# Even mixer: regrouped per-head PE tile order, and head state and table loads issued one head earlier

A Trainium2 kernel in raw Bass, reviewed for correctness before it was run.

## The reference

~~~python
import math
import jax, jax.numpy as jnp
from jax import lax
import numpy as np
D_MODEL = 1024
BATCH = 1
SEQ = 1024
DEPTH = 2
DEC_BATCH = 8
DEC_SEQ = 8
PAST_LEN = 8192
PAGE_SIZE = 128
N_EVEN = (DEPTH + 1) // 2
N_ODD = DEPTH // 2
H_RET = 4
DK_RET = 128
DV_RET = 128
ROPE_BASE = 10000.0
H_HG = 4
DK_HG = 128
DV_HG = 128
IN_EVEN = 2 * H_RET * DK_RET + 2 * H_RET * DV_RET + 2 * H_HG * DK_HG + 2 * H_HG * DV_HG
MIX_EVEN = H_RET * DV_RET + H_HG * DV_HG
H_SSD = 16
P_SSD = 64
N_SSD = 128
G_SSD = 2
D_INNER = H_SSD * P_SSD
CONV_W = 4
CONV_DIM = D_INNER + 2 * G_SSD * N_SSD
S5_GS = 16
S5_WIDTH = D_MODEL // 2
S5_G = S5_WIDTH // S5_GS
S5_P = 64
IN_ODD = D_INNER + CONV_DIM + H_SSD + S5_WIDTH
MIX_ODD = D_INNER + S5_WIDTH
D_FF = 4 * D_MODEL
CHUNK = 128
CHUNK_VEC = 64
EPS = 1e-6
kernel_name = 'hybrid_retention_hgrn2_ssd_s5_decode_step'
def _rmsnorm(x, w):
    xf = x.astype(jnp.float32)
    y = xf * lax.rsqrt(jnp.mean(xf * xf, axis=-1, keepdims=True) + EPS)
    return (y * w.astype(jnp.float32)).astype(x.dtype)
def _split(x, sizes):
    out, start = [], 0
    for s in sizes:
        out.append(x[..., start:start + s])
        start += s
    return out
def _rope(x, pos):
    half = x.shape[-1] // 2
    inv_freq = ROPE_BASE ** (-jnp.arange(half, dtype=jnp.float32) / half)
    ang = pos[:, None] * inv_freq[None, :]
    cos = jnp.cos(ang)[None, :, None, :]
    sin = jnp.sin(ang)[None, :, None, :]
    x1, x2 = x[..., :half], x[..., half:]
    return jnp.concatenate([x1 * cos - x2 * sin, x1 * sin + x2 * cos], axis=-1)
def _pick_chunk(t, c):
    return c if t % c == 0 else t
def _to_chunks(a, c):
    b, t = a.shape[:2]
    return jnp.moveaxis(a.reshape((b, t // c, c) + a.shape[2:]), 1, 0)
def _from_chunks(a):
    n, b, c = a.shape[:3]
    return jnp.moveaxis(a, 0, 1).reshape((b, n * c) + a.shape[3:])
def _scalar_decay_recurrence(q, k, v, log_a, s0, chunk):
    c = _pick_chunk(q.shape[1], chunk)
    causal = jnp.tril(jnp.ones((c, c), dtype=bool))
    def step(s, blk):
        qc, kc, vc, lc = blk
        cum = jnp.cumsum(lc, axis=1)
        diff = cum[:, :, None, :] - cum[:, None, :, :]
        decay = jnp.exp(jnp.where(causal[None, :, :, None], diff, -jnp.inf))
        scores = jnp.einsum('bthn,bshn->btsh', qc, kc) * decay
        o = (jnp.einsum('btsh,bshp->bthp', scores, vc)
             + jnp.einsum('bthn,bhnp->bthp', qc, s) * jnp.exp(cum)[..., None])
        to_end = jnp.exp(cum[:, -1:, :] - cum)
        s_new = (s * jnp.exp(cum[:, -1, :])[:, :, None, None]
                 + jnp.einsum('bshn,bshp->bhnp', kc * to_end[..., None], vc))
        return s_new, o
    blocks = (_to_chunks(q, c), _to_chunks(k, c), _to_chunks(v, c), _to_chunks(log_a, c))
    s_t, o = lax.scan(step, s0, blocks)
    return _from_chunks(o), s_t
def _vector_decay_recurrence(q, k, v, log_f, s0, chunk):
    c = _pick_chunk(q.shape[1], chunk)
    causal = jnp.tril(jnp.ones((c, c), dtype=bool))
    def step(s, blk):
        qc, kc, vc, lc = blk
        cum = jnp.cumsum(lc, axis=1)
        diff = cum[:, :, None] - cum[:, None]
        decay = jnp.exp(jnp.where(causal[None, :, :, None, None], diff, -jnp.inf))
        scores = jnp.einsum('btshk,bshk->btsh', qc[:, :, None] * decay, kc)
        o = (jnp.einsum('btsh,bshv->bthv', scores, vc)
             + jnp.einsum('bthk,bhkv->bthv', qc * jnp.exp(cum), s))
        s_new = (s * jnp.exp(cum[:, -1])[..., None]
                 + jnp.einsum('bshk,bshv->bhkv', kc * jnp.exp(cum[:, -1:] - cum), vc))
        return s_new, o
    blocks = (_to_chunks(q, c), _to_chunks(k, c), _to_chunks(v, c), _to_chunks(log_f, c))
    s_t, o = lax.scan(step, s0, blocks)
    return _from_chunks(o), s_t
def _linear_combine(e1, e2):
    a1, b1 = e1
    a2, b2 = e2
    return a1 * a2, a2 * b1 + b2
def _s5(u, h0_re, h0_im, lam_re, lam_im, log_step, b_re, b_im, c_re, c_im, d):
    f32 = jnp.float32
    lam = lax.complex(lam_re.astype(f32), lam_im.astype(f32))
    dt = jnp.exp(log_step.astype(f32))[:, None]
    lam_bar = jnp.exp(lam * dt)
    b_bar = ((lam_bar - 1.0) / lam)[..., None] * lax.complex(b_re.astype(f32), b_im.astype(f32))
    bu = jnp.einsum('btgc,gpc->btgp', u.astype(jnp.complex64), b_bar)
    h0 = lax.complex(h0_re.astype(f32), h0_im.astype(f32))
    bu = bu.at[:, 0].add(lam_bar * h0)
    a = jnp.broadcast_to(lam_bar, bu.shape)
    _, hs = lax.associative_scan(_linear_combine, (a, bu), axis=1)
    c = lax.complex(c_re.astype(f32), c_im.astype(f32))
    y = jnp.einsum('btgp,gcp->btgc', hs, c).real + d.astype(f32).reshape(S5_G, S5_GS) * u
    h_last = hs[:, -1]
    return y, h_last.real, h_last.imag
def _even_mixer(h, pos, s_ret, s_hg, w_in, w_out, ret_norm_w, hg_norm_w, lb):
    f32 = jnp.float32
    bsz, t, _ = h.shape
    proj = jnp.einsum('btd,de->bte', h, w_in)
    q_r, k_r, v_r, g_r, q_h, f_h, i_h, g_h = _split(
        proj, [H_RET * DK_RET] * 2 + [H_RET * DV_RET] * 2 + [H_HG * DK_HG] * 2 + [H_HG * DV_HG] * 2)
    q_r = _rope(q_r.astype(f32).reshape(bsz, t, H_RET, DK_RET), pos)
    k_r = _rope(k_r.astype(f32).reshape(bsz, t, H_RET, DK_RET), pos) * (DK_RET ** -0.5)
    v_r = v_r.astype(f32).reshape(bsz, t, H_RET, DV_RET)
    log_gamma = jnp.log1p(-jnp.exp2(-5.0 - jnp.arange(H_RET, dtype=f32)))
    o_r, s_ret_new = _scalar_decay_recurrence(
        q_r, k_r, v_r, jnp.broadcast_to(log_gamma, (bsz, t, H_RET)), s_ret.astype(f32), CHUNK)
    mu = jnp.mean(o_r, axis=-1, keepdims=True)
    var = jnp.mean(jnp.square(o_r - mu), axis=-1, keepdims=True)
    o_r = (o_r - mu) * lax.rsqrt(var + EPS) * ret_norm_w.astype(f32)
    o_r = o_r.reshape(bsz, t, H_RET * DV_RET) * jax.nn.silu(g_r.astype(f32))
    f = lb + (1.0 - lb) * jax.nn.sigmoid(f_h.astype(f32))
    f = f.reshape(bsz, t, H_HG, DK_HG)
    q_h = q_h.astype(f32).reshape(bsz, t, H_HG, DK_HG)
    i_h = i_h.astype(f32).reshape(bsz, t, H_HG, DV_HG)
    o_h, s_hg_new = _vector_decay_recurrence(q_h, 1.0 - f, i_h, jnp.log(f), s_hg.astype(f32), CHUNK_VEC)
    o_h = o_h * lax.rsqrt(jnp.mean(o_h * o_h, axis=-1, keepdims=True) + EPS) * hg_norm_w.astype(f32)
    o_h = o_h.reshape(bsz, t, H_HG * DV_HG) * jax.nn.silu(g_h.astype(f32))
    mix = jnp.concatenate([o_r, o_h], axis=-1).astype(h.dtype)
    out = jnp.einsum('bte,ed->btd', mix, w_out)
    return out, s_ret_new.astype(s_ret.dtype), s_hg_new.astype(s_hg.dtype)
def _odd_mixer(h, s_ssm, s_conv, s_re, s_im, w_in, w_out, conv_w, conv_b, dt_bias, a_log, d_ssm,
               ssm_norm_w, lam_re, lam_im, log_step, b_re, b_im, c_re, c_im, s5_d, w_glu, b_glu):
    f32 = jnp.float32
    bsz, t, _ = h.shape
    proj = jnp.einsum('btd,de->bte', h, w_in)
    z, xbc, dt, u = _split(proj, [D_INNER, CONV_DIM, H_SSD, S5_WIDTH])
    xbc_in = jnp.concatenate([s_conv.astype(f32), xbc.astype(f32)], axis=1)
    conv = lax.conv_general_dilated(
        xbc_in, conv_w.astype(f32)[:, None, :], window_strides=(1,), padding='VALID',
        dimension_numbers=('NWC', 'WIO', 'NWC'), feature_group_count=CONV_DIM)
    conv_new = xbc_in[:, -(CONV_W - 1):]
    xbc = jax.nn.silu(conv + conv_b.astype(f32))
    xs, bm, cm = _split(xbc, [D_INNER, G_SSD * N_SSD, G_SSD * N_SSD])
    xs = xs.reshape(bsz, t, H_SSD, P_SSD)
    bm = jnp.repeat(bm.reshape(bsz, t, G_SSD, N_SSD), H_SSD // G_SSD, axis=2)
    cm = jnp.repeat(cm.reshape(bsz, t, G_SSD, N_SSD), H_SSD // G_SSD, axis=2)
    dt = jax.nn.softplus(dt.astype(f32) + dt_bias.astype(f32))
    a = -jnp.exp(a_log.astype(f32))
    y, s_ssm_new = _scalar_decay_recurrence(cm, bm, xs * dt[..., None], dt * a, s_ssm.astype(f32), CHUNK)
    y = y + d_ssm.astype(f32)[:, None] * xs
    y = y.reshape(bsz, t, D_INNER) * jax.nn.silu(z.astype(f32))
    yg = y.reshape(bsz, t, G_SSD, D_INNER // G_SSD)
    yg = yg * lax.rsqrt(jnp.mean(yg * yg, axis=-1, keepdims=True) + EPS)
    y = yg.reshape(bsz, t, D_INNER) * ssm_norm_w.astype(f32)
    yd, re_new, im_new = _s5(u.astype(f32).reshape(bsz, t, S5_G, S5_GS), s_re, s_im, lam_re, lam_im,
                             log_step, b_re, b_im, c_re, c_im, s5_d)
    g = jax.nn.gelu(yd.reshape(bsz, t, S5_WIDTH))
    yd = g * jax.nn.sigmoid(jnp.einsum('bte,ef->btf', g, w_glu.astype(f32)) + b_glu.astype(f32))
    mix = jnp.concatenate([y, yd], axis=-1).astype(h.dtype)
    out = jnp.einsum('bte,ed->btd', mix, w_out)
    return (out, s_ssm_new.astype(s_ssm.dtype), conv_new.astype(s_conv.dtype),
            re_new.astype(s_re.dtype), im_new.astype(s_im.dtype))
def _ffn(h, w_up, w_down):
    return jnp.einsum('btf,fd->btd', jnp.square(jax.nn.relu(jnp.einsum('btd,df->btf', h, w_up))), w_down)
def _forward(x, pos_offset, s_ret, s_hg, s_ssm, s_conv, s_re, s_im, p):
    t = x.shape[1]
    pos = jnp.arange(pos_offset, pos_offset + t, dtype=jnp.float32)
    lb_all = jnp.cumsum(jax.nn.softmax(p['hgrn_lower_bounds'].astype(jnp.float32), axis=0), axis=0)
    ret_l, hg_l, ssm_l, conv_l, re_l, im_l = [], [], [], [], [], []
    h = x
    for layer in range(DEPTH):
        i = layer // 2
        hn = _rmsnorm(h, p['norm_mix_pre'][layer])
        if layer % 2 == 0:
            mix, sr, sh = _even_mixer(hn, pos, s_ret[i], s_hg[i], p['w_in_even'][i], p['w_out_even'][i],
                                      p['ret_norm_w'][i], p['hgrn_norm_w'][i], lb_all[i])
            ret_l.append(sr)
            hg_l.append(sh)
        else:
            mix, ss, sc, sre, sim = _odd_mixer(
                hn, s_ssm[i], s_conv[i], s_re[i], s_im[i], p['w_in_odd'][i], p['w_out_odd'][i],
                p['conv_w'][i], p['conv_b'][i], p['dt_bias'][i], p['a_log'][i], p['d_ssm'][i],
                p['ssm_norm_w'][i], p['s5_lam_re'][i], p['s5_lam_im'][i], p['s5_log_step'][i],
                p['s5_b_re'][i], p['s5_b_im'][i], p['s5_c_re'][i], p['s5_c_im'][i], p['s5_d'][i],
                p['w_glu'][i], p['b_glu'][i])
            ssm_l.append(ss)
            conv_l.append(sc)
            re_l.append(sre)
            im_l.append(sim)
        h = h + _rmsnorm(mix, p['norm_mix_post'][layer])
        ff = _ffn(_rmsnorm(h, p['norm_ffn_pre'][layer]), p['w_ffn_up'][layer], p['w_ffn_down'][layer])
        h = h + _rmsnorm(ff, p['norm_ffn_post'][layer])
    return (h, jnp.stack(ret_l), jnp.stack(hg_l), jnp.stack(ssm_l), jnp.stack(conv_l),
            jnp.stack(re_l), jnp.stack(im_l))
def setup_inputs(seed: int = 0) -> dict:
    key = jax.random.key(seed)
    ks = iter(jax.random.split(key, 48))
    f32 = jnp.float32
    def nrm(shape, scale):
        return jax.random.normal(next(ks), shape, f32) * scale
    def unif(shape, lo, hi):
        return jax.random.uniform(next(ks), shape, f32, lo, hi)
    dt0 = jnp.exp(unif((N_ODD, H_SSD), math.log(1e-3), math.log(1e-1)))
    return {
        'x_prompt': nrm((BATCH, SEQ, D_MODEL), 1.0),
        'x_sample': nrm((DEC_BATCH, DEC_SEQ, D_MODEL), 1.0),
        'state_ret': nrm((N_EVEN, DEC_BATCH, H_RET, DK_RET, DV_RET), 0.5),
        'state_hgrn': nrm((N_EVEN, DEC_BATCH, H_HG, DK_HG, DV_HG), 0.5),
        'state_ssm': nrm((N_ODD, DEC_BATCH, H_SSD, N_SSD, P_SSD), 0.5),
        'state_conv': nrm((N_ODD, DEC_BATCH, CONV_W - 1, CONV_DIM), 1.0),
        'state_s5_re': nrm((N_ODD, DEC_BATCH, S5_G, S5_P), 0.5),
        'state_s5_im': nrm((N_ODD, DEC_BATCH, S5_G, S5_P), 0.5),
        'norm_mix_pre': 1.0 + nrm((DEPTH, D_MODEL), 0.05),
        'norm_mix_post': 1.0 + nrm((DEPTH, D_MODEL), 0.05),
        'norm_ffn_pre': 1.0 + nrm((DEPTH, D_MODEL), 0.05),
        'norm_ffn_post': 1.0 + nrm((DEPTH, D_MODEL), 0.05),
        'w_in_even': nrm((N_EVEN, D_MODEL, IN_EVEN), D_MODEL ** -0.5),
        'w_out_even': nrm((N_EVEN, MIX_EVEN, D_MODEL), MIX_EVEN ** -0.5),
        'ret_norm_w': 1.0 + nrm((N_EVEN, H_RET, DV_RET), 0.05),
        'hgrn_lower_bounds': nrm((N_EVEN + 1, H_HG * DK_HG), 0.1),
        'hgrn_norm_w': 1.0 + nrm((N_EVEN, H_HG, DV_HG), 0.05),
        'w_in_odd': nrm((N_ODD, D_MODEL, IN_ODD), D_MODEL ** -0.5),
        'conv_w': nrm((N_ODD, CONV_W, CONV_DIM), CONV_W ** -0.5),
        'conv_b': nrm((N_ODD, CONV_DIM), 0.02),
        'dt_bias': dt0 + jnp.log(-jnp.expm1(-dt0)),
        'a_log': jnp.log(unif((N_ODD, H_SSD), 1.0, 16.0)),
        'd_ssm': 1.0 + nrm((N_ODD, H_SSD), 0.05),
        'ssm_norm_w': 1.0 + nrm((N_ODD, D_INNER), 0.05),
        's5_lam_re': -0.5 + nrm((N_ODD, S5_G, S5_P), 0.01),
        's5_lam_im': math.pi * jnp.arange(S5_P, dtype=f32) + nrm((N_ODD, S5_G, S5_P), 0.01),
        's5_log_step': unif((N_ODD, S5_G), math.log(1e-3), math.log(1e-1)),
        's5_b_re': nrm((N_ODD, S5_G, S5_P, S5_GS), (2 * S5_GS) ** -0.5),
        's5_b_im': nrm((N_ODD, S5_G, S5_P, S5_GS), (2 * S5_GS) ** -0.5),
        's5_c_re': nrm((N_ODD, S5_G, S5_GS, S5_P), (2 * S5_P) ** -0.5),
        's5_c_im': nrm((N_ODD, S5_G, S5_GS, S5_P), (2 * S5_P) ** -0.5),
        's5_d': nrm((N_ODD, S5_WIDTH), 0.5),
        'w_glu': nrm((N_ODD, S5_WIDTH, S5_WIDTH), S5_WIDTH ** -0.5),
        'b_glu': nrm((N_ODD, S5_WIDTH), 0.02),
        'w_out_odd': nrm((N_ODD, MIX_ODD, D_MODEL), MIX_ODD ** -0.5),
        'w_ffn_up': nrm((DEPTH, D_MODEL, D_FF), D_MODEL ** -0.5),
        'w_ffn_down': nrm((DEPTH, D_FF, D_MODEL), D_FF ** -0.5),
    }
def reference(x_prompt, x_sample, state_ret, state_hgrn, state_ssm, state_conv, state_s5_re, state_s5_im,
              norm_mix_pre, norm_mix_post, norm_ffn_pre, norm_ffn_post, w_in_even, w_out_even, ret_norm_w,
              hgrn_lower_bounds, hgrn_norm_w, w_in_odd, conv_w, conv_b, dt_bias, a_log, d_ssm, ssm_norm_w,
              s5_lam_re, s5_lam_im, s5_log_step, s5_b_re, s5_b_im, s5_c_re, s5_c_im, s5_d, w_glu, b_glu,
              w_out_odd, w_ffn_up, w_ffn_down):
    p = dict(norm_mix_pre=norm_mix_pre, norm_mix_post=norm_mix_post, norm_ffn_pre=norm_ffn_pre,
             norm_ffn_post=norm_ffn_post, w_in_even=w_in_even, w_out_even=w_out_even, ret_norm_w=ret_norm_w,
             hgrn_lower_bounds=hgrn_lower_bounds, hgrn_norm_w=hgrn_norm_w, w_in_odd=w_in_odd, conv_w=conv_w,
             conv_b=conv_b, dt_bias=dt_bias, a_log=a_log, d_ssm=d_ssm, ssm_norm_w=ssm_norm_w,
             s5_lam_re=s5_lam_re, s5_lam_im=s5_lam_im, s5_log_step=s5_log_step, s5_b_re=s5_b_re,
             s5_b_im=s5_b_im, s5_c_re=s5_c_re, s5_c_im=s5_c_im, s5_d=s5_d, w_glu=w_glu, b_glu=b_glu,
             w_out_odd=w_out_odd, w_ffn_up=w_ffn_up, w_ffn_down=w_ffn_down)
    bp = x_prompt.shape[0]
    z_ret = jnp.zeros((N_EVEN, bp, H_RET, DK_RET, DV_RET), state_ret.dtype)
    z_hg = jnp.zeros((N_EVEN, bp, H_HG, DK_HG, DV_HG), state_hgrn.dtype)
    z_ssm = jnp.zeros((N_ODD, bp, H_SSD, N_SSD, P_SSD), state_ssm.dtype)
    z_conv = jnp.zeros((N_ODD, bp, CONV_W - 1, CONV_DIM), state_conv.dtype)
    z_re = jnp.zeros((N_ODD, bp, S5_G, S5_P), state_s5_re.dtype)
    z_im = jnp.zeros((N_ODD, bp, S5_G, S5_P), state_s5_im.dtype)
    y_prompt, ret_p, hgrn_p, ssm_p, conv_p, s5re_p, s5im_p = _forward(
        x_prompt, 0, z_ret, z_hg, z_ssm, z_conv, z_re, z_im, p)
    y_sample, ret_s, hgrn_s, ssm_s, conv_s, s5re_s, s5im_s = _forward(
        x_sample, PAST_LEN, state_ret, state_hgrn, state_ssm, state_conv, state_s5_re, state_s5_im, p)
    return (y_prompt, y_sample, ret_p, ret_s, hgrn_p, hgrn_s, ssm_p, ssm_s, conv_p, conv_s,
            s5re_p, s5re_s, s5im_p, s5im_s)
_drawn_inputs = setup_inputs
def setup_inputs(seed=0):
    import zlib
    import numpy as np
    out = dict(_drawn_inputs(seed))
    spreads = {}
    factors = {'s5_lam_re': 14.93, 'w_glu': 3.167, 'b_glu': 64.0}
    for name, (base, spread) in spreads.items():
        noise = np.random.default_rng([zlib.crc32(name.encode()), seed]).standard_normal(out[name].shape)
        drawn = base * np.exp(spread * noise) if base else spread * noise
        out[name] = __import__('jax').numpy.asarray(drawn.astype(out[name].dtype))
    for name, factor in factors.items():
        out[name] = (out[name] * factor).astype(out[name].dtype)
    return out
~~~

## The kernel before

This version passed the check below.

Parts that the change does not touch are left out, as marked.

~~~python
import math
from contextlib import ExitStack
import numpy as np
import concourse.bass as bass
from concourse import mybir
D = 1024
KC = D // 128
SEQ, NSEQ, DSEQ = 1024, 8, 8
SMP = NSEQ * DSEQ
T = SEQ + SMP
CH = 128
NCH = SEQ // CH
PAST = 8192
H_RET, H_HG = 4, 4
DFF = 4 * D
EPS = 1e-6
GROUP = 4
NGROUP = DFF // 128 // GROUP
LEFT = (3 * 512 - T) // 2
PIECES = ((0, 512 - LEFT), (512 - LEFT, 1024 - LEFT), (1024 - LEFT, T))
LEVELS = (64, 32, 16, 8, 4, 2, 1)
SCH, NSC = 8, SEQ // 8
SG, SGS, SP = 32, 16, 64
PAIRS = SG // 2
NU = NSC + NSEQ
H_SSD, G_SSD, CONV_W = 16, 2, 4
HG = H_SSD // G_SSD
NXC = 12
CPAD = CONV_W - 1
SIDE = [("dt",)] + [("xbc", g, f) for g in range(G_SSD) for f in range(6)] \
    + [("z", g, q) for g in range(G_SSD) for q in range(4)]
SIDE_AFTER = {("uf", 3): 3, ("ut", 2): 1, ("ut", 5): 1, ("ut", 8): 1, ("ug", 3): 3, ("w", 8): 1, ("w", PAIRS - 1): 3}
SIDE_AFTER.update({("t", a): 1 for a in range(0, PAIRS, 2)})
CCOL = CPAD + SEQ + NSEQ * (CPAD + DSEQ)
YSLOTS = 4
DTH = (SEQ // 2, T - SEQ // 2)
ITEMS = G_SSD * (NCH + 1)
FINISH = NCH + 1
def constants():
# ... lines 40 to 45 left out
    pos = np.concatenate([np.arange(SEQ), np.tile(np.arange(DSEQ), NSEQ) + PAST]).astype(f)
# ... lines 47 to 64 left out
    out["ret_qpow"] = np.stack([q[0] for q in qpow])
    out["ret_decay"] = np.concatenate([np.concatenate([a, b], 1) for a, b in zip(dtab, dtab8)], 1)
    out["ret_kend"] = np.concatenate(kend + kend8, 1)
    out["ret_dec"] = np.concatenate(rdec, 1)
    causal = (s <= t).astype(f)
# ... lines 70 to 77 left out
def program(nc, I, O, C):
    f32, f32r, u8 = mybir.dt.float32, mybir.dt.float32r, mybir.dt.uint8
    ACT, ALU = mybir.ActivationFunctionType, mybir.AluOpType
    ds = bass.ds
    ctx = ExitStack()
    with ctx:
        sems = []
        def sem(name):
            s = ctx.enter_context(nc.semaphore(name))
            sems.append(s)
            return s
        COL = 4 * T
# ... lines 90 to 93 left out
        XN = at
        ACCB = XN + 16 * COL
        RES = ACCB + 8 * COL
        HID = RES + 8 * COL
        WB = HID + 16 * COL
        CB = WB + 4 * 4096
# ... lines 100 to 119 left out
        decay_at = cat[0]
        decay = const("ret_decay", [192])
        mask_f = place("level_masks_f32", [8 * 128], f32, HID + 5 * COL)
        kend = const("ret_kend", [2 * H_RET])
        rdec = const("ret_dec", [H_RET * 16])
        same = const("same_seq", [NSEQ])
        hnw = const("head_norm_w", [H_RET + H_HG])
        bounds = const("bounds", [2 * H_HG])
        lb = const("lower_bound", [H_HG])
# ... lines 129 to 136 left out
        proj = [[scratch(f"proj{s}_{j}", [T]) for j in range(6)] for s in range(2)]
        tab_a, tab_b, tab_q = (scratch(n, [T]) for n in ("tab_a", "tab_b", "tab_q"))
        ktok, vtok = scratch("k_tok", [9, 128]), scratch("v_tok", [9, 128])
        at_sb = scratch("scores", [T])
        states = scratch("states", [NCH + 1, 128])
        s_old, s_new = scratch("s_old", [NSEQ, 128]), scratch("s_new", [NSEQ, 128])
        vexp = scratch("v_by_seq", [NSEQ, 128])
        f0, f1 = scratch("f0", [T]), scratch("f1", [T])
# ... lines 145 to 245 left out
        ps = ctx.enter_context(nc.psum_tensor("ps", [128, 4096], f32))
        u_dram = nc.dram_tensor("u_dram", [T, 512], f32).ap()
        p_dram = nc.dram_tensor("p_dram", [len(SIDE), 128, T], f32).ap()
        y_dram = nc.dram_tensor("y_dram", [T, 512], f32).ap()
        h_dram = nc.dram_tensor("h_dram", [128, KC * T], f32).ap()
# ... lines 251 to 266 left out
        s_hi = sem("x_hi_ready")
        s_lo = sem("x_lo_ready")
        s_h = sem("h_chunk_ready")
        s_spill = sem("h_spilled")
        s_back = sem("h_back")
        s_xload = [sem(f"x_loaded{s}") for s in range(2)]
# ... lines 273 to 277 left out
        s_proj = sem("proj_ready")
        s_tab = sem("tables_loaded")
        s_sld = sem("head_state_loaded")
        s_sst = sem("head_state_stored")
        s_rot = sem("q_k_prepared")
        s_vtok = sem("v_tok_ready")
        s_ktok = sem("k_tok_ready")
        s_vexp = sem("v_by_seq_ready")
        s_at = sem("scores_ready")
        s_states = sem("states_ready")
        s_snew = sem("sample_states_ready")
        s_o = sem("head_out_ready")
        s_cent = sem("head_out_centered")
        s_osq = sem("head_squares_ready")
        s_ors = sem("head_rstd_ready")
        s_head = sem("head_done")
        s_lbd = sem("bound_difference_ready")
        s_lb = sem("bound_ready")
# ... lines 296 to 349 left out
        s_yo = sem("ssd_y_placed")
        s_sol = [sem(f"ssm_state_loaded{s}") for s in range(2)]
        s_sou = sem("ssm_state_used")
        s_snr = sem("ssm_state_new_ready")
        s_sns = [sem(f"ssm_state_stored{s}") for s in range(2)]
        s_spr = sem("ssm_prompt_state_stored")
        s_inter = sem("sample_inter_ready")
        s_gated = sem("ssd_gated")
        s_gsq = sem("ssd_squares_ready")
        s_gsu = sem("ssd_squares_used")
        s_grs = sem("ssd_rstd_ready")
        s_stage = sem("projection_staged")
        s_side = sem("projection_stored")
        s_dtl = sem("dt_loaded")
        s_cload = [sem(f"conv_in_loaded{g}") for g in range(G_SSD)]
        s_zload = sem("gate_loaded")
        s_half = sem("half_out_done")
        s_group = sem("ssd_group_done")
        s_ytr = sem("y_tile_ready")
        n_out = [0]
        xtiles = [(t * 128, 128, "x_prompt", t * 128) for t in range(NCH)] + [(SEQ, SMP, "x_sample", 0)]
        xp = I["x_prompt"].rearrange("b t d -> (b t) d")
        xs = I["x_sample"].rearrange("b t d -> (b t) d")
        yp = O["y_prompt"].rearrange("b t d -> (b t) d")
        ys = O["y_sample"].rearrange("b t d -> (b t) d")
        tile_at = {}
        tiles = [0]
        tiles_after = []
        def plan(*name):
            tile_at[name] = tiles[0]
            tiles[0] += 1
        def plan_unit(*names):
            for name in names:
                plan(*name)
            tiles_after.append(tiles[0])
        unit0 = {}
        def plan_ffn(l):
            unit0["ffn", l] = len(tiles_after)
            ups = lambda g: [plan_unit(("up", l, g, j)) for j in range(GROUP)]
            downs = lambda g: [plan_unit(("down", l, g, 2 * j), ("down", l, g, 2 * j + 1)) for j in range(4)]
            ups(0)
            for g in range(1, NGROUP):
                ups(g)
                downs(g - 1)
            downs(NGROUP - 1)
        RET_PARTS = (("v", "k"), ("a", "d"), ("u", "o"), ("m", "q"))
        HG_PARTS = (("v", "l0", "l1", "l2"), ("l3", "l4", "l5"), ("l6", "l7", "k", "d"), ("u", "o", "q"))
        def plan_even():
            unit0["even"] = len(tiles_after)
            for h in range(H_RET + H_HG + 1):
                for j in range(4):
                    if h < H_RET + H_HG:
                        plan_unit(("proj", h, j))
                    if h >= 1:
                        for name in (RET_PARTS if h - 1 < H_RET else HG_PARTS)[j]:
                            plan(name, h - 1)
            unit0["out", 0] = len(tiles_after)
            for j in range(KC):
                plan_unit(("out", 0, j))
        def plan_mlp(l):
            plan("ss", 4 * l + 1)
            plan("ss", 4 * l + 2)
            plan_ffn(l)
            plan("ss", 4 * l + 3)
        side_steps, side_unit = {}, []
        def plan_side(*step):
            for _ in range(SIDE_AFTER.get(step, 0)):
                k = len(side_unit)
                side_steps.setdefault(step, []).append(k)
                side_unit.append(len(tiles_after))
                plan_unit(SIDE[k])
        def plan_odd():
            unit0["u"] = len(tiles_after)
            for q in range(4):
                plan_unit(("uf", q))
            plan_side("uf", 3)
            plan("pt")
            plan("ct")
            plan("h0t")
            for t in range(9):
                plan("ut", t)
                plan_side("ut", t)
            for i in range(4):
                plan("ug", i)
                plan_side("ug", i)
            plan("bu", 0)
            for a in range(PAIRS):
                if a + 1 < PAIRS:
                    plan("bu", a + 1)
                plan("w", a)
                plan_side("w", a)
            plan("hs")
# ... lines 442 to 487 left out
        N_UNITS = len(tiles_after)
        relu_base = {0: 0, 1: 4 * NGROUP}
        N_HEADS = H_RET + H_HG
        N_CONST = 25
# ... lines 492 to 507 left out
        def _(sp):
            def load(n, i, tstride, src, k, c):
                s = n % 2
                if n >= 2 and tiles_after[n - 2] is None:
                    sp.wait_ge(s_half, (n - 2 - unit0["out", 1]) // 3 + 1)
                elif n >= 2:
                    sp.wait_ge(s_tile, tiles_after[n - 2] + i * tstride)
                sp.dma_start(w_raw[s][:, 0:k * c].rearrange("p (k c) -> p k c", k=k), src).then_inc(s_wload[s], 16)
            def load_ffn(l):
                n0 = unit0["ffn", l]
# ... lines 518 to 533 left out
            def load_even():
                w = I["w_in_even"]
                n = unit0["even"]
                for h in range(N_HEADS):
                    for j in range(4):
                        col = h // H_RET * 2048 + 512 * j + 128 * (h % H_RET)
                        load(n, 0, 0, w[0, :, col:col + 128].rearrange("(k p) c -> p k c", p=128), 8, 128)
                        n += 1
# ... lines 542 to 545 left out
            def load_odd():
# ... lines 547 to 564 left out
                for g in range(G_SSD):
                    if g:
                        sp.wait_ge(s_s5, 4)
                    for f in range(6):
                        src, dst = p_dram[1 + 6 * g + f], cin[g][:, f, :]
                        sp.dma_start(dst[:, CPAD:CPAD + SEQ], src[:, 0:SEQ]).then_inc(s_cload[g], 16)
                        sp.dma_start(dst[:, CPAD + SEQ:CCOL].rearrange("p (b t) -> p b t", b=NSEQ)[:, :, CPAD:],
                                     src[:, SEQ:T].rearrange("p (b t) -> p b t", b=NSEQ)).then_inc(s_cload[g], 16)
                for g in range(G_SSD):
                    if g:
# ... lines 575 to 582 left out
            for name, dst in (("ident", ident), ("ones", ones), ("level_mask", mask_f),
                              ("ret_kend", kend), ("ret_dec", rdec), ("same_seq", same)):
                sp.dma_start(dst[:, :], C[name]).then_inc(s_const, 16)
            slow = dict(allow_slow_non_contiguous=True)
            sp.dma_start(hnw[:, 0:H_RET], I["ret_norm_w"][0].rearrange("h p -> p h"), **slow).then_inc(s_const, 16)
            sp.dma_start(hnw[:, H_RET:], I["hgrn_norm_w"][0].rearrange("h p -> p h"), **slow).then_inc(s_const, 16)
            for u in range(2):
                sp.dma_start(ssm_d[64 * u:64 * u + 64, :], I["d_ssm"][0:1, u:H_SSD:2].broadcast_to([64, KC]),
                             **slow).then_inc(s_const, 16)
            for dst, src in ((ssm_nw, I["ssm_norm_w"]), (s5_dw, I["s5_d"]), (glu_b, I["b_glu"])):
                sp.dma_start(dst[:, :], src[0].rearrange("(q p) -> p q", p=128), **slow).then_inc(s_const, 16)
            for i, src in enumerate((I["dt_bias"], I["a_log"])):
                sp.dma_start(dt_par[0:H_SSD, i:i + 1], src[0].rearrange("(h o) -> h o", o=1), **slow)\
                   .then_inc(s_const, 16)
            for r in range(2):
                sp.dma_start(bounds[:, H_HG * r:H_HG * (r + 1)], I["hgrn_lower_bounds"][r].rearrange("(h p) -> p h", p=128),
                             **slow).then_inc(s_const, 16)
            for k, name in enumerate(["norm_mix_pre", "norm_mix_post", "norm_ffn_pre", "norm_ffn_post"] * 2):
                sp.dma_start(normw[:, k * KC:(k + 1) * KC], I[name][k // 4, :].rearrange("(c p) -> p c", p=128),
                             allow_slow_non_contiguous=True).then_inc(s_const, 16)
            for t, (col, n, src, row) in enumerate(xtiles):
                if t >= 2:
                    sp.wait_ge(s_tile, tile_at["x", t - 2] + 1)
# ... lines 606 to 610 left out
            yt = 0
            for t, (col, n, src, row) in enumerate(xtiles):
                sp.wait_ge(s_ytr, t + 1)
                sp.dma_start((ys if n == SMP else yp)[row:row + n, :], xt[t % 2][0:n, :]).then_inc(s_yst[t % 2], 16)
# ... lines 615 to 617 left out
        def _(pool):
            one = ones[:, 0:1].broadcast_to([128, 1024])
            pool.wait_ge(s_const, 16 * N_CONST)
            def split(s, i):
# ... lines 622 to 632 left out
        def _(pe):
# ... lines 634 to 637 left out
            def gemm(n, i, p, pstride, off, ks, wstep, hi, lo, first=True, last=True, rk=0, ready=None):
                s = n % 2
                out = wide(claim(p, i, pstride) if first else big(p))
                for k in range(ks):
                    if ready is not None:
                        pe.wait_ge(ready[0], ready[2] + k + 1)
                        pe.wait_ge(ready[1], ready[2] + k + 1)
                    wh = w_hi[s][:, k * wstep + off:k * wstep + off + 128]
                    wl = w_lo[s][:, k * wstep + off:k * wstep + off + 128]
                    for j, (w, x) in enumerate(((wh, hi), (wh, lo), (wl, hi))):
                        for a, b in PIECES:
                            mm = pe.matmul(out[:, a:b], w, x[:, rk + k, a:b], start=first and k == 0 and j == 0,
                                           stop=last and k == ks - 1 and j == 2)
                return mm
            def unit_ready(n, i, stride):
# ... lines 653 to 664 left out
            def operand(f):
                return s_hi, s_lo, KC * f
            def ffn(l):
                n0, p0 = unit0["ffn", l], tile_at["up", l, 0, 0]
# ... lines 669 to 691 left out
                downs(1, n0 + 8 * (g - 1) + 4, p0 + 12 * (g - 1) + 4, 0, r0 + 4 * g)
            def tile_sum(out, src):
                for a, b in PIECES:
                    mm = pe.matmul(out[:, a:b], ones[:, :], src[:, a:b], start=True, stop=True)
                mm.then_inc(s_tile, 1)
            def chunks(out, lhs, rhs, n=NCH + 1):
# ... lines 698 to 700 left out
                mm.then_inc(s_tile, 1)
            def to_tokens(out, src):
                for c in range(NCH + 1):
                    a, b = c * CH, min(c * CH + CH, T)
                    mm = pe.transpose(out[0:b - a, a:a + 128], src[:, a:b], ident[:, :])
                mm.then_inc(s_tile, 1)
            def head_tile(name, h):
                ret = h < H_RET
                g = proj[h % 2]
                p = tile_at[name, h]
                if name == "v":
                    pe.wait_ge(s_proj, 4 * h + 3)
                    to_tokens(claim(p), g[4])
                elif name == "k":
                    pe.wait_ge(s_rot if ret else s_khat, (h if ret else h - H_RET) + 1)
                    to_tokens(claim(p), g[2] if ret else f1)
                elif name == "a":
                    pe.wait_ge(s_rot, h + 1)
                    chunks(claim(p), g[2], g[0])
                elif name == "l0":
                    pe.wait_ge(s_f, h - H_RET + 1)
                    pe.wait_ge(s_proj, 4 * h + 1)
                    chunks(claim(p), g[1], g[0])
                elif name[0] == "l":
                    l = int(name[1]) - 1
                    pe.wait_ge(s_qk, 7 * (h - H_RET) + l + 1)
                    qk = (tab_q, f0)[l % 2]
                    chunks(claim(p), qk, qk, NCH + (LEVELS[l] < DSEQ))
                elif name == "d":
                    pe.wait_ge(s_ktok, h + 1)
                    pe.wait_ge(s_vtok, h + 1)
                    out = claim(p)
# ... lines 733 to 742 left out
                elif name == "o":
                    qh = g[1] if ret else g[3]
                    pe.wait_ge(s_at, h + 1)
                    pe.wait_ge(s_states, h + 1)
                    pe.wait_ge(s_sld, 16 * (h + 1))
                    out = claim(p)
                    for c in range(NCH):
# ... lines 750 to 765 left out
            def even():
                n = unit0["even"]
                for h in range(N_HEADS + 1):
                    for j in range(4):
                        if h < N_HEADS:
                            unit_ready(n, 0, 0)
                            gemm(n, 0, tile_at["proj", h, j], 0, 0, 8, 128, x_hi, x_lo,
                                 ready=None if h or j else operand(0)).then_inc(s_tile, 1)
                            n += 1
                        if h >= 1:
                            for name in (RET_PARTS if h - 1 < H_RET else HG_PARTS)[j]:
                                head_tile(name, h - 1)
                for j in range(KC):
# ... lines 779 to 787 left out
            def s5():
# ... lines 789 to 884 left out
                for c, (col, m, _, _) in enumerate(xtiles):
                    for i, src in enumerate((dt_f, cum_f)):
                        o = 32 * c + 16 * i
                        mm = pe.transpose(out[0:m, o:o + 16], src[0:H_SSD, col:col + m], ident[0:H_SSD, 0:H_SSD])
                mm.then_inc(s_tile, 1)
                for t, (col, n, _, _) in enumerate(xtiles):
# ... lines 891 to 903 left out
            def ssd_scores(i):
                g, c, a, m = item(i)
                out = claim(tile_at["cb", i])
                for h in range(HG):
                    k = HG * g + h
                    pe.matmul(out[0:m, m * h:m * h + m], ident[0:H_SSD, k:k + 1].broadcast_to([H_SSD, m]),
                              cum_f[0:H_SSD, a:a + m], start=True, stop=True)
                for h in range(HG if c == NCH else 0):
                    k = HG * g + h
                    pe.matmul(out[:, 512 + 8 * h:512 + 8 * h + 8], ident[0:H_SSD, k:k + 1].broadcast_to([H_SSD, 128]),
                              cum_f[0:H_SSD, SEQ + DSEQ - 1:T:DSEQ], start=True, stop=True)
                pe.matmul(out[0:m, 1024:1024 + m], bc_f[g][:, 0, a:a + m], bc_f[g][:, 1, a:a + m], start=True, stop=True)
# ... lines 916 to 1016 left out
        def _(act):
            def squares(k, src, ready, base):
                for c in range(KC):
                    if ready is not None:
                        act.wait_ge(ready, base + c + 1)
                    square(src, c)
            def square(src, c):
                act.activation(sq[c][:, :], src[:, c, :], ACT.Square).then_inc(s_sq, 1)
            def square_to_sum(k, c):
                if c > 3:
# ... lines 1027 to 1045 left out
            def ffn(l):
                r0 = relu_base[l]
                p0 = tile_at["up", l, 0, 0]
                act.wait_ge(s_spill, 16 * (2 * l + 2))
                def ups(par, p, i, r):
                    for j in range(GROUP):
                        act.wait_ge(s_tile, p + j + 1 + i * 24)
                        s = relu2[j % 2]
                        if not (j < 2 and r == r0):
                            act.wait_ge(s_hidlo, r + j - 1 + i * 8)
                        act.activation(s[:, :], wide(big(p + j)), ACT.Relu)
                        act.drain().then_inc(s_pfree[(p + j) % 2], 1)
                        act.nop().then_inc(s_r2, 1)
                        act.activation(hid_hi[:, GROUP * par + j, :], s[:, :], ACT.Square).then_inc(s_hidhi, 1)
                ups(0, p0, 0, r0)
                with act.Fori(0, NGROUP // 2 - 1) as i:
                    ups(1, p0 + 4, i, r0 + 4)
                    ups(0, p0 + 16, i, r0 + 8)
                ups(1, p0 + 12 * (NGROUP - 1) - 8, 0, r0 + 4 * (NGROUP - 1))
            def spill(k, count):
                act.wait_ge(s_xtr if k == 0 else s_h, count)
                act.dma_start(h_dram, h_sb[:, :, :].rearrange("p c t -> p (c t)")).then_inc(s_spill, 16)
            def restore():
                act.dma_start(h_sb[:, :, :].rearrange("p c t -> p (c t)"), h_dram).then_inc(s_back, 16)
            def load_proj(h, j):
                if h == 0 and j == 0:
                    act.wait_ge(s_spill, 16)
                if h >= 2 and j == 0:
                    act.wait_ge(s_head, h - 1)
                g, ret = proj[h % 2], h < H_RET
                out = wide(tile_ready("proj", h, j))
                slot = ((0, 2, 4, 5), (0, 2, 4, 5))[ret][j]
                func = ACT.Silu if j == 3 else ACT.Sigmoid if j == 1 and not ret else ACT.Copy
                act.activation(g[slot][:, :], out, func)
                if ret and j < 2:
                    act.activation(g[slot + 1][64:128, :], out[0:64, :], ACT.Copy)
                    act.activation(g[slot + 1][0:64, :], out[64:128, :], ACT.Copy)
                freed("proj", h, j)
                act.nop().then_inc(s_proj, 1)
            def tokens(h, name, dst, ready, by=None):
                out = tile_ready(name, h)
                one = {} if by is None else dict(scale=by[:, h:h + 1])
                eight = {} if by is None else dict(scale=by[0:SMP, H_RET + h:H_RET + h + 1])
                act.activation(dst[:, 0:NCH, :], out[:, 0:SEQ].rearrange("p (c f) -> p c f", c=NCH), ACT.Copy, **one)
                act.activation(dst[0:SMP, NCH, :], out[0:SMP, SEQ:SEQ + 128], ACT.Copy, **eight)
                freed(name, h)
                act.nop().then_inc(ready, 1)
            def level(h, l):
                i = 7 * (h - H_RET) + l
                n = T if LEVELS[l] < DSEQ else SEQ
                act.wait_ge(s_ldiff, i + 1)
                e = (tab_a, tab_b)[l % 2]
                act.activation(e[:, 0:n], e[:, 0:n], ACT.Exp).then_inc(s_lexp, 1)
            def head_part(h, j):
                ret = h < H_RET
                g = proj[h % 2]
                i = h - H_RET
                src = (I["state_ret"] if ret else I["state_hgrn"])[0, :, h % H_RET].rearrange("b k v -> k b v")
                prompt = (O["ret_p"] if ret else O["hgrn_p"])[0, 0, h % H_RET]
                sample = (O["ret_s"] if ret else O["hgrn_s"])[0, :, h % H_RET].rearrange("b k v -> k b v")
                if j == 0:
                    if h >= 1:
                        act.wait_ge(s_head, h)
                    act.dma_start(s_old[:, :, :], src).then_inc(s_sld, 16)
                    if ret:
                        if h == 0:
                            act.dma_start(tab_a[:, :], C["rope_cos"]).then_inc(s_tab, 16)
                            act.dma_start(tab_b[:, :], C["rope_sin"]).then_inc(s_tab, 16)
                        act.dma_start(decay[:, :], C["ret_decay"][:, 192 * h:192 * (h + 1)]).then_inc(s_tab, 16)
                        act.dma_start(tab_q[:, :], C["ret_qpow"][h:h + 1, :].broadcast_to([128, T]))\
                           .then_inc(s_tab, 16)
                    tokens(h, "v", vtok, s_vtok)
                    if ret:
                        tokens(h, "k", ktok, s_ktok, kend)
                    else:
                        act.wait_ge(s_f, i + 1)
                        act.activation(g[3][:, :], g[2][:, :], ACT.Ln).then_inc(s_lnf, 1)
                        act.wait_ge(s_cum, 2 * i + 1)
                        act.activation(g[3][:, :], g[2][:, :], ACT.Exp).then_inc(s_ecum, 1)
                        act.wait_ge(s_cum, 2 * i + 2)
                        act.activation(f1[:, :], f1[:, :], ACT.Exp).then_inc(s_kexp, 1)
                        for l in (0, 1):
                            level(h, l)
                elif j == 1 and not ret:
                    for l in (2, 3, 4):
                        level(h, l)
                elif j == 2:
                    if ret:
                        output(h, prompt, sample)
                    else:
                        for l in (5, 6):
                            level(h, l)
                        tokens(h, "k", ktok, s_ktok)
                    if h == N_HEADS - 1:
                        act.wait_ge(s_head, N_HEADS - 1)
                        mixer_hi(0, KC - 1)
                elif j == 3:
                    if not ret:
                        output(h, prompt, sample)
                    if ret:
                        act.wait_ge(s_cent, h + 1)
                    act.activation(f0[:, :], acc[:, h, :], ACT.Square).then_inc(s_osq, 1)
                    power(wide(tile_ready("q", h)), f1[:, :], 1.0 / 128)
                    freed("q", h)
                    act.nop().then_inc(s_ors, 1)
            def output(h, prompt, sample):
                out = tile_ready("o", h)
                act.activation(acc[:, h, :], out[:, 0:T], ACT.Copy)
                freed("o", h)
                act.nop().then_inc(s_o, 1)
                act.wait_ge(s_states, h + 1)
                act.dma_start(prompt, states[:, NCH, :]).then_inc(s_sst, 16)
                act.wait_ge(s_snew, h + 1)
                act.dma_start(sample, s_new[:, :, :]).then_inc(s_sst, 16)
            def even():
                act.wait_ge(s_lbd, 1)
                act.activation(lb[:, :], lb[:, :], ACT.Sigmoid).then_inc(s_lb, 1)
                for h in range(N_HEADS + 1):
                    for j in range(4):
                        if h < N_HEADS:
                            load_proj(h, j)
                        if h >= 1:
                            head_part(h - 1, j)
                act.wait_ge(s_head, N_HEADS)
                restore()
                mixer_hi(KC - 1, KC)
            def mixer_hi(c0, c1):
                for c in range(c0, c1):
                    act.activation(x_hi[:, c, :], acc[:, c, :], ACT.Copy).then_inc(s_hi, 1)
            def out_tiles(l):
                act.wait_ge(s_lo, KC * (2 + 3 * l))
                if l == 0:
                    act.wait_ge(s_sst, 32 * N_HEADS)
                for j in range(KC):
                    act.activation(acc[:, j, :], wide(tile_ready("out", l, j)), ACT.Copy)
                    freed("out", l, j)
                    square_to_sum(4 * l + 1, j)
            def side(*step):
                for k in side_steps.get(step, ()):
                    out = wide(tile_ready(*SIDE[k]))
                    if k:
                        act.wait_ge(s_side, 16 * k)
                    act.activation(stage[:, :], out, ACT.Silu if SIDE[k][0] == "z" else ACT.Copy)
                    freed(*SIDE[k])
                    act.nop().then_inc(s_stage, 1)
                    act.wait_ge(s_stage, k + 1)
                    act.dma_start(p_dram[k], stage[:, :]).then_inc(s_side, 16)
            def silu(g, f):
                act.wait_ge(s_conv, 6 * g + f + 1)
                dst = x_f[g][:, f, :] if f < 4 else bc_f[g][:, f - 4, :]
                act.activation(dst, dst, ACT.Silu).then_inc(s_xbc, 1)
            def earlier_inputs(g):
                act.wait_ge(s_cload[g], 16 * 12)
                before = cin[g][:, :, CPAD + SEQ:CCOL].rearrange("p f (b t) -> p f b t", b=NSEQ)[:, :, :, 0:CPAD]
                taken = cw[:, :, 0:24].rearrange("p f (b r) -> p f b r", b=NSEQ)
                act.activation(before[:, 0:4], taken[:, 4 * g:4 * g + 4], ACT.Copy)
                act.activation(before[:, 4:6], taken[:, 8 + g:NXC:2], ACT.Copy)
                act.drain().then_inc(s_cin, 1)
            def y_tokens(t):
                col, n, _, _ = xtiles[t]
                act.dma_start(ytok[t % YSLOTS][0:n, :], y_dram[col:col + n, :]).then_inc(s_ytl[t % YSLOTS], 16)
            def s5():
                act.wait_ge(s_spill, 16 * 3)
                act.wait_ge(s_lo, KC * 4)
                for i, name in enumerate(("s5_lam_re", "s5_lam_im")):
                    act.dma_start(pp[0:PAIRS, i, :], I[name][0].rearrange("(a u) p -> a (u p)", u=2)).then_inc(s5_load, 16)
# ... lines 1212 to 1300 left out
                for a in range(PAIRS):
                    side("t", a)
                    if a + 1 < PAIRS:
                        toeplitz(a + 1)
                    if a and a % 4 == 0:
                        act.wait_ge(s_yc, a)
                        act.dma_start(ysample[:, :, 32 * a - 128:32 * a], ycs[0:NSEQ, :, :]).then_inc(s_ycsst, 16)
# ... lines 1308 to 1464 left out
        def _(dve):
# ... lines 1466 to 1472 left out
            def sum_squares(k, c):
                dve.wait_ge(s_sq, KC * k + c + 1)
                if c:
                    dve.tensor_tensor(sq[0][:, :], sq[0][:, :], sq_of(c)[:, :], ALU.add)
                    dve.drain().then_inc(s_sum, 1)
            def norm_pre(k, w, src, n0, base):
                norm_rstd(k)
                for c in range(KC):
                    if n0 + c >= 2:
                        dve.wait_ge(s_hi, base + c - 1) if base + c - 1 > 0 else None
                    dve.scalar_tensor_tensor(nt[c % 2][:, :], src[:, c, :], normw[:, w * KC + c:w * KC + c + 1],
                                             rstd[:, :], ALU.mult, ALU.mult).then_inc(s_nt, 1)
                    if c >= 1:
                        lo(base, c - 1)
                lo(base, KC - 1)
            def lo(base, c):
                dve.wait_ge(s_hi, base + c + 1)
                dve.tensor_tensor(x_lo[:, c, :], nt[c % 2][:, :], x_hi[:, c, :].bitcast(f32),
                                  ALU.subtract).then_inc(s_lo, 1)
                dve.drain()
            def norm_post(k, w):
# ... lines 1494 to 1500 left out
            def ffn(l):
# ... lines 1502 to 1512 left out
                def downs(p, i, j0=0, j1=KC):
                    for j in range(j0, j1):
                        dve.wait_ge(s_tile, p + j + 1 + i * 24)
                        dve.tensor_tensor(acc[:, j, :], acc[:, j, :], wide(big(p + j)), ALU.add)
                        dve.drain().then_inc(s_pfree[(p + j) % 2], 1)
                dve.wait_ge(s_spill, 16 * (2 * l + 2))
                dve.memset(acc[:, :, :], 0.0)
                dve.drain()
# ... lines 1521 to 1534 left out
            V, M, A, S = dve, ALU.mult, ALU.add, ALU.subtract
            def prepare_ret(h):
                g = proj[h % 2]
                for j, a, b in ((0, g[0], g[1]), (1, g[2], g[3])):
                    dve.wait_ge(s_proj, 4 * h + j + 1)
                    dve.wait_ge(s_tab, 32 * (h + 2))
                    dve.tensor_tensor(a[:, :], a[:, :], tab_a[:, :], M)
                    dve.tensor_tensor(b[:, :], b[:, :], tab_b[:, :], M)
# ... lines 1543 to 1545 left out
                dve.tensor_tensor(g[1][:, :], g[0][:, :], tab_q[:, :], M)
                dve.drain().then_inc(s_rot, 1)
            def by_seq(h):
                dve.wait_ge(s_vtok, h + 1)
                dve.tensor_tensor(vexp[0:SMP, :, :], vtok[0:SMP, NCH, :].unsqueeze(1).broadcast_to([SMP, NSEQ, 128]),
                                  same[0:SMP, :].unsqueeze(2).broadcast_to([SMP, NSEQ, 128]), M).then_inc(s_vexp, 1)
            def state_sums(h):
                d, base = (rdec, 16 * h) if h < H_RET else (dec, 0)
# ... lines 1554 to 1563 left out
                x = filled("u", h)
                dve.wait_ge(s_sld, 16 * (h + 1))
                for b in range(NSEQ):
                    dve.scalar_tensor_tensor(s_new[:, b, :], s_old[:, b, :], d[:, base + NCH + b:base + NCH + b + 1],
                                             x[:, 128 * b:128 * (b + 1)], M, A)
                freed("u", h)
                dve.nop().then_inc(s_snew, 1)
            def finish(h):
                if h < H_RET:
# ... lines 1573 to 1581 left out
                dve.wait_ge(s_proj, 4 * h + 4)
                dve.tensor_tensor(acc[:, h, :], acc[:, h, :], proj[h % 2][5][:, :], M).then_inc(s_head, 1)
            def ret_head(h):
                prepare_ret(h)
# ... lines 1586 to 1590 left out
                freed("a", h)
                dve.nop().then_inc(s_at, 1)
                state_sums(h)
                finish(h)
# ... lines 1595 to 1614 left out
            def hg_head(h):
# ... lines 1616 to 1660 left out
                take(h, "l7", 7)
                dve.nop().then_inc(s_at, 1)
                state_sums(h)
                finish(h)
# ... lines 1665 to 2037 left out
            def mixer_lo(f, c0, c1):
                for c in range(c0, c1):
                    dve.wait_ge(s_hi, KC * f + c + 1)
                    dve.tensor_tensor(x_lo[:, c, :], acc[:, c, :], x_hi[:, c, :].bitcast(f32), S).then_inc(s_lo, 1)
            dve.wait_ge(s_const, 16 * N_CONST)
            dve.tensor_copy(masks[:, :], mask_f[:, :])
# ... lines 2044 to 2060 left out
            norm_pre(4, 4, h_sb, 16, 24)
            dve.wait_ge(s_spill, 16 * 3)
            s5_params()
            s5_scan()
# ... lines 2065 to 2079 left out
OUTS = {
# ... lines 2081 to 2088 left out
def kernel(**inputs):
# ... lines 2090 to 2093 left out
    def given(prefix, named):
        aps = {}
        for name, a in named.items():
            a = np.ascontiguousarray(a)
            arrays[prefix + name] = a
            aps[name] = nc.dram_tensor(prefix + name, a.shape, mybir.dt.from_np(a.dtype), kind="ExternalInput").ap()
# ... lines 2100 to 2102 left out
    outs = {name: nc.dram_tensor("out_" + name, shape, mybir.dt.float32, kind="ExternalOutput").ap()
# ... lines 2104 to 2108 left out
~~~

## The change

The change moves the per-head DMAs (`s_old`, `decay`, `tab_q`, and the rope tables for head 0) out of `head_part(h, 0)` into a new `head_loads`. It is issued near the end of the previous head, so the transfers hide behind compute. The blanket `s_head` wait is replaced by waits on the actual last users of each buffer. `RET_PARTS` and `HG_PARTS` are regrouped so that the next head's projection GEMMs reach the PE sooner, between dependent head tiles. Values are meant to be unchanged.

~~~diff
--- before.py
+++ after.py
@@ -391,10 +391,10 @@
             for g in range(1, NGROUP):
                 ups(g)
                 downs(g - 1)
             downs(NGROUP - 1)
-        RET_PARTS = (("v", "k"), ("a", "d"), ("u", "o"), ("m", "q"))
-        HG_PARTS = (("v", "l0", "l1", "l2"), ("l3", "l4", "l5"), ("l6", "l7", "k", "d"), ("u", "o", "q"))
+        RET_PARTS = (("v",), ("k", "a", "d"), ("u", "o"), ("m", "q"))
+        HG_PARTS = (("v", "l0"), ("l1", "l2", "l3", "l4"), ("l5", "l6", "l7", "k", "d"), ("u", "o", "q"))
         def plan_even():
             unit0["even"] = len(tiles_after)
             for h in range(H_RET + H_HG + 1):
                 for j in range(4):
@@ -1095,39 +1095,46 @@
                 n = T if LEVELS[l] < DSEQ else SEQ
                 act.wait_ge(s_ldiff, i + 1)
                 e = (tab_a, tab_b)[l % 2]
                 act.activation(e[:, 0:n], e[:, 0:n], ACT.Exp).then_inc(s_lexp, 1)
+            def head_loads(h):
+                ret = h < H_RET
+                src = (I["state_ret"] if ret else I["state_hgrn"])[0, :, h % H_RET].rearrange("b k v -> k b v")
+                if h == 0:
+                    act.wait_ge(s_lo, KC)
+                    act.dma_start(tab_a[:, :], C["rope_cos"]).then_inc(s_tab, 16)
+                    act.dma_start(tab_b[:, :], C["rope_sin"]).then_inc(s_tab, 16)
+                else:
+                    act.wait_ge(s_tile, tile_at["o", h - 1] + 1)
+                    act.wait_ge(s_snew, h)
+                act.dma_start(s_old[:, :, :], src).then_inc(s_sld, 16)
+                if ret:
+                    if h:
+                        act.wait_ge(s_rot, h)
+                        act.wait_ge(s_at, h)
+                    act.dma_start(decay[:, :], C["ret_decay"][:, 192 * h:192 * (h + 1)]).then_inc(s_tab, 16)
+                    act.dma_start(tab_q[:, :], C["ret_qpow"][h:h + 1, :].broadcast_to([128, T]))\
+                       .then_inc(s_tab, 16)
             def head_part(h, j):
                 ret = h < H_RET
                 g = proj[h % 2]
                 i = h - H_RET
-                src = (I["state_ret"] if ret else I["state_hgrn"])[0, :, h % H_RET].rearrange("b k v -> k b v")
                 prompt = (O["ret_p"] if ret else O["hgrn_p"])[0, 0, h % H_RET]
                 sample = (O["ret_s"] if ret else O["hgrn_s"])[0, :, h % H_RET].rearrange("b k v -> k b v")
                 if j == 0:
-                    if h >= 1:
-                        act.wait_ge(s_head, h)
-                    act.dma_start(s_old[:, :, :], src).then_inc(s_sld, 16)
-                    if ret:
-                        if h == 0:
-                            act.dma_start(tab_a[:, :], C["rope_cos"]).then_inc(s_tab, 16)
-                            act.dma_start(tab_b[:, :], C["rope_sin"]).then_inc(s_tab, 16)
-                        act.dma_start(decay[:, :], C["ret_decay"][:, 192 * h:192 * (h + 1)]).then_inc(s_tab, 16)
-                        act.dma_start(tab_q[:, :], C["ret_qpow"][h:h + 1, :].broadcast_to([128, T]))\
-                           .then_inc(s_tab, 16)
                     tokens(h, "v", vtok, s_vtok)
-                    if ret:
-                        tokens(h, "k", ktok, s_ktok, kend)
-                    else:
+                    if not ret:
                         act.wait_ge(s_f, i + 1)
                         act.activation(g[3][:, :], g[2][:, :], ACT.Ln).then_inc(s_lnf, 1)
                         act.wait_ge(s_cum, 2 * i + 1)
                         act.activation(g[3][:, :], g[2][:, :], ACT.Exp).then_inc(s_ecum, 1)
                         act.wait_ge(s_cum, 2 * i + 2)
                         act.activation(f1[:, :], f1[:, :], ACT.Exp).then_inc(s_kexp, 1)
                         for l in (0, 1):
                             level(h, l)
-                elif j == 1 and not ret:
+                elif j == 1 and ret:
+                    tokens(h, "k", ktok, s_ktok, kend)
+                elif j == 1:
                     for l in (2, 3, 4):
                         level(h, l)
                 elif j == 2:
                     if ret:
@@ -1141,8 +1148,10 @@
                         mixer_hi(0, KC - 1)
                 elif j == 3:
                     if not ret:
                         output(h, prompt, sample)
+                    if h + 1 < N_HEADS:
+                        head_loads(h + 1)
                     if ret:
                         act.wait_ge(s_cent, h + 1)
                     act.activation(f0[:, :], acc[:, h, :], ACT.Square).then_inc(s_osq, 1)
                     power(wide(tile_ready("q", h)), f1[:, :], 1.0 / 128)
@@ -1159,8 +1168,10 @@
                 act.dma_start(sample, s_new[:, :, :]).then_inc(s_sst, 16)
             def even():
                 act.wait_ge(s_lbd, 1)
                 act.activation(lb[:, :], lb[:, :], ACT.Sigmoid).then_inc(s_lb, 1)
+                act.wait_ge(s_spill, 16)
+                head_loads(0)
                 for h in range(N_HEADS + 1):
                     for j in range(4):
                         if h < N_HEADS:
                             load_proj(h, j)
~~~

## The check

The check is the build for the chip, then a run in the instruction-level simulator with its race detector on. The run must end, and the outputs must be finite and agree with the reference within bounds. The ways it can end:

A. it passes
B. a data race: two accesses to the same memory (SBUF, PSUM or DRAM) that nothing orders, a PSUM bank conflict among them
C. a semaphore race: a wait that different increments can meet, or an increment or clear that is not ordered with a wait and can change what the wait sees
D. deadlock or hang: instructions wait on each other for ever, whether the build finds the cycle, the simulator stops, or the run times out
E. NaN or inf turns up in an output or on the way
F. wrong values: finite, but they differ from the reference by more than the check allows
G. a read of memory that was never written or still holds another tile's data, or an access out of bounds
H. the build refuses the kernel: no space, an operand or instruction that the hardware rules do not allow, or a check of the builder such as low-precision accumulation
I. the chip stops the program with an error

## The review, before the run

**Early DMAs at head 0.** `scratch` adds up to 18·4352 + 26112 = 104448 bytes, exactly 24 COL, which is the size of RES plus HID. If it starts at RES, `tab_b` lands at HID + 5·COL, on top of `mask_f`.
- `head_loads(0)` now runs before any projection is loaded. It follows `act.wait_ge(s_spill, 16)` and `act.wait_ge(s_lo, KC)`.
- The first wait ends the spill's read of `h_sb`.
- The eighth `s_lo` increment comes after `dve.tensor_copy(masks[:, :], mask_f[:, :])` and every `norm_pre` read in DVE order, with `dve.drain()` between.
- ACT's `x_hi` writes and the squares feed that chain through `s_hi` and `s_sq`.
- No cycle arises. The old `load_proj(0, 0)` already needed `s_lo` at KC through its GEMM.

**`s_old` reuse.** Its readers are PE tile `o` and the DVE `s_new` update. `head_loads(h)` waits `tile_at["o", h - 1] + 1` and `s_snew >= h`. The latter is raised after `freed("u", h)`. Both earlier `s_sld` waits have therefore passed before the next 16 arrive.

**`tab_q` and `decay` reuse.** `tab_q` is read in `prepare_ret`, which drains into `s_rot`. `decay` is consumed with tile `a`, before `freed("a", h)` and the `s_at` nop. `head_loads(h)` waits `s_rot >= h` and `s_at >= h`. HG heads use `tab_q` as a level buffer but load no table there.

**`s_tab` count.** Head 0 adds 64 and each later retention head adds 32, which matches `32 * (h + 2)`. The next pair is issued only after the previous `s_rot`, so no wait can be met by the wrong increments.

**Removed `s_head` wait.** For heads 1 to 6, `load_proj(h + 1, 0)` still waits `s_head >= h` immediately before `head_part(h, 0)`. Only head 7 loses it.
- `vtok` is written after tile `v`, which follows `o(6)` on the PE. `by_seq(6)` should be ordered through `s_vexp` and tile `u`.
- The `f1` Exp waits `s_cum`, which DVE raises after `finish(6)`.
- `g[3]` waits `s_f`, and the levels wait `s_ldiff`.
- `mixer_hi` keeps its own `s_head` wait.

**Retention tile order.** The order is now proj0, v, proj1, k, a, d. With two PSUM slots, proj1 needs proj0 freed, k needs v, a needs proj1, and d needs k. ACT drains proj0, v, proj1, k in that order. `plan_even`, PE `even()` and `tiles_after` all derive from the same tuples. The total tile count is unchanged, so later parities hold.

**HG tile order, the place of least trust, because `hg_head` is hidden.** The offsets are proj0 0, v 1, l0 2, proj1 3, l1–l4 4–7, proj2 8, l5–l7 9–11, k 12, d 13, proj3 14.
- ACT issues Exp 0 and 1 before proj1, 2–4 before proj2, then 5 and 6, then k.
- Tile l(n+1) needs Exp n. PE needs Exp 0–3 before proj2, and ACT reaches proj2 only after Exp 4, so neither waits for something behind it.
- New slot dependence: l1 needs l0 taken. The old order already forced that take before Exp 2 could run, because proj1 came after l2, whose slot needed l0.
- New slot dependence: l2 needs proj1 freed by ACT. That requires only Exp 0 and 1.
- New slot dependence: l5 needs l4 taken. Previously proj2 needed l4 taken before Exp 5, so DVE already takes l4 before the step that uses Exp 5.
- l6 needs proj2 freed, which precedes Exp 5 anyway. k needs l6 taken and d needs l7 taken, as before.
- The DVE order that avoided deadlock before therefore likely does so now.

**`head_loads` inside ACT.** For retention heads, `output` at j == 2 already waited tile `o` and `s_snew`. For HG heads, `output` runs just before. The added waits cannot block ACT permanently.

**Values and build.** Operands, dtypes, shapes and activation functions are identical. `src` is no longer used in `head_part`. The keys `("o", h - 1)` exist. PSUM tiles write the same extents as before.

Chances: A 91%, B 4%, C 1%, D 2%, E 0.5%, F 0.5%, G 0.5%, H 0.4%, I 0.1%.

Forecast: A

## The result

The version passed the check.

## An earlier try

An earlier version of this change failed with a data race:

~~~text
RaceCondition: Single-core race (core 0)
WRITE(tab_b_88) without proper synchronization with prior op READ(norm_t0_222) which is DVE instruction #27, but this WRITE is only synchronized with DVE instructions through #26. The current op is SDMA packets on HWDGE queue of Activation (qActDynamicHW) engines 0,1,2,3,4,5,6,7,8,9,10,11,12,13,14,15 (#2 on engine 0).
Prior Instruction I-16698 : DVE TensorTensor wait:S[x_hi_ready]>=7 out=[dt.float32r@x_lo_50_set+6528:[[8704, 128], [1, 1088]]] in=[dt.float32@norm_t0_222_set:[[1088, 128], [1, 1088]], dt.float32@x_hi_49_set+6528:[[8704, 128], [1, 1088]]] op=AluOpType.subtract  update:S[x_lo_ready]++1
Current Instruction I-14704 : ACT DMACopy out=[dt.float32@tab_b_88_set:[[1088, 128], [1, 1088]]] in=[dt.float32@table_rope_sin_set:[[1088, 128], [1, 1088]]] queue=qActDynamicHW mode=Copy oob_is_err=True cce_op=AluOpType.bypass single_packet=False ant_dge_precooked=True  update:S[tables_loaded]+=16
~~~

From that version to this one:

~~~diff
--- before.py
+++ after.py
@@ -1094,18 +1094,19 @@
                 i = 7 * (h - H_RET) + l
                 n = T if LEVELS[l] < DSEQ else SEQ
                 act.wait_ge(s_ldiff, i + 1)
                 e = (tab_a, tab_b)[l % 2]
                 act.activation(e[:, 0:n], e[:, 0:n], ACT.Exp).then_inc(s_lexp, 1)
             def head_loads(h):
                 ret = h < H_RET
                 src = (I["state_ret"] if ret else I["state_hgrn"])[0, :, h % H_RET].rearrange("b k v -> k b v")
                 if h == 0:
+                    act.wait_ge(s_lo, KC)
                     act.dma_start(tab_a[:, :], C["rope_cos"]).then_inc(s_tab, 16)
                     act.dma_start(tab_b[:, :], C["rope_sin"]).then_inc(s_tab, 16)
                 else:
                     act.wait_ge(s_tile, tile_at["o", h - 1] + 1)
                     act.wait_ge(s_snew, h)
                 act.dma_start(s_old[:, :, :], src).then_inc(s_sld, 16)
                 if ret:
                     if h:
                         act.wait_ge(s_rot, h)
~~~

## Which parts matter

Each of these was run through the same check:

- the change without its part at lines 1145 to 1163 (from `if ret:`) of the kernel before: deadlocked ("DeadlockException: Deadlock detected! / simulate(): machine quiescent with 10 timeline(s) still parked — deadlock: /   core 0 I-14741: parked on SemWait { wait: SyncWait { sync_type: semaphore, id: 104, ant_name: Some("tile_done"), wait_mode: sem_ge_imm, wait_value: Some(18), wait_reg: None }, receive_overhead_ns: 8 }")

## Why

**Head 0's rope tables.** This is the place where an earlier try failed. It lacked only `act.wait_ge(s_lo, KC)`, and the tool reported a WRITE of `tab_b_88` against a READ of `norm_t0_222` with nothing ordering the two. So `tab_b` and the norm buffer `nt[0]` share bytes.

The reader is the `lo(base, c)` subtract. It waits `x_hi_ready` at 7 and writes `x_lo` at offset 6528. Since 6528 = 6·1088, this is c = 6, and `nt[6 % 2]` is `nt[0]`. In `norm_pre`, the multiply for c = 7 comes just before `lo(base, 6)`, and `lo(base, 7)` comes last. The DMA was ordered "only synchronized with DVE instructions through #26", one short of that subtract at #27. The printed order suggests that #26 is the c = 7 multiply, which ACT's own `x_hi` work would need.

`lo` raises `s_lo` once per chunk, so `act.wait_ge(s_lo, KC)` waits for all eight subtracts, c = 6 and c = 7 included. The wait cannot close a cycle. The first projection GEMM already needs `operand(0)`, that is `s_hi` and `s_lo` up to 8, and ACT must see that tile before it goes on. The other wait at the call, `act.wait_ge(s_spill, 16)`, is the one that `load_proj(0, 0)` already made.

**The calls to `head_loads`.** The run with both call sites left out (lines 1145 to 1163) deadlocked. The change had removed the old loads from `head_part`, so in the printed code nothing then raises `s_sld` or `s_tab`. `prepare_ret(0)` opens `ret_head(0)` on DVE and stops at `dve.wait_ge(s_tab, 32 * (h + 2))`, which asks for 64. `s_rot` stays down. On the PE, tile `k` waits `s_rot`, and later work on ACT waits for that tile. The tool shows a wait on `tile_done` at 18. Which tile that is depends on lines left out.

**Counts.** Head 0 issues four table DMAs, so `s_tab` reaches 64. Each of heads 1 to 3 adds 32, giving 96, 128 and 160, which match `32 * (h + 2)`. Each wait asks for the whole of what has been issued, and the next pair follows `act.wait_ge(s_rot, h)`. `s_sld` gets 16 per head against `16 * (h + 1)`. One increment of either kind too few would stall DVE or the PE. That was not run separately.

**Reuse of `s_old`, `tab_q` and `decay`.** `head_loads(h)` waits for tile `o` of head h − 1 and for `s_snew` at h. These cover the PE's wait on the loaded state and the DVE update of `s_new`. For retention heads it also waits `s_rot` and `s_at`. `tab_q`'s printed retention use ends before the drain that raises `s_rot`. HG heads load no table, so their use of `tab_q` as a level buffer meets no DMA. By this point `output` has already made ACT wait for tile `o` and `s_snew`, so those two are repeated in ACT's order. Leaving any of these waits out was not run.

**The dropped `s_head` wait.** In the same trip of `even`, `load_proj(h + 1, 0)` waits `s_head` at h just before `head_part(h, 0)`, for h from 1 to 6. Only head 7 loses the wait. The pass with the race detector on shows no conflict there.

**Tile order.** `plan_even` and the PE loop read the same tuples, and the ACT call for retention `k` moved to j == 1 with its tile. Much of `hg_head` is left out. The pass shows that the new slot order ends, and the printed text alone does not prove it.

## On a chip

No chip run is shown, so real timing and any gain from the earlier loads are open. On completion counting, the skill page on DMA bandwidth and descriptors warns that DMAs sharing a semaphore can satisfy a partial wait early. For `s_tab` and `s_sld` the code waits for the full total issued, and the next loads are issued only after those waits have passed (through `s_rot`, tile `o` and `s_snew`), so that hazard is closed for these two.

## The review in hindsight

The forecast of A was right. The deciding step was the head 0 paragraph. It saw that the load now runs before any projection and that `tab_b` may lie over a buffer of the earlier phase. It then closed the doubt with the eighth `s_lo` increment, coming after "every `norm_pre` read in DVE order". That is the line whose absence made the earlier try race.

It named `mask_f` as the bytes at risk, from a layout worked out under the assumption that scratch starts at RES. The race that was shown is with `norm_t0`. The review's wording covers the norm reads, so the conclusion stands, though it did not say that the norm buffer itself is under `tab_b`.

The split of the `s_head` wait was counted correctly, with head 7 alone losing it. The argument there rests partly on `s_vexp` ordering that the review marked as "should be". The pass agrees but does not prove that link by itself.

## What to carry to other kernels

When a load moves earlier, list every buffer that shares its bytes, including those of the phase before, and wait for the last access, read or write, of each. Here the writer was ordered one DVE instruction short of the reported read, and the version that waits for the full count of the reader's semaphore passed. When a load moves into a helper, check that every wait on its semaphore still has a call that raises it, for the first trip and for each later one. When several DMAs share a semaphore, check that each wait asks for the full total of the DMAs it counts and that any further DMA on it is issued only after that wait has passed, or by an engine already ordered after the completion of those DMAs.
